# A change to a kernel

A Trainium2 kernel in Tile. Each change is traced through the code before it is run; then its result is given, and at the end why.

## The inputs

From the reference program:

~~~python
D_MODEL = 1024
BATCH = 1
SEQ = 1024
DEPTH = 2
DEC_BATCH = 1
DEC_SEQ = 32
PAST_LEN = 512
CHUNK = 64
HEAD_DIM = 64
H_A = 8
N_IDX_HEADS = 8
D_IDX = 64
TOPK_MAX = 256
T5_BUCKETS = 32
T5_MAX_DIST = 128
H_B = 8
DK_B = 64
DV_B = 64
CONV_B = 4
H_C = 8
DK_C = 32
DV_C = 64
H_D = 8
BAND_CHUNKS = 8
REL_CLIP = 128
D_FF = 2816
CONV_FF = 3
N_EVEN = (DEPTH + 1) // 2
N_ODD = DEPTH // 2
ALPHA = (2 * DEPTH) ** 0.25
BETA_INIT = (8 * DEPTH) ** -0.25
W_A = H_A * HEAD_DIM
W_B = H_B * DV_B
W_C = H_C * DV_C
W_D = H_D * HEAD_DIM
EVEN_SIZES = (W_A, W_A, W_A, N_IDX_HEADS * D_IDX, D_IDX, N_IDX_HEADS, 2 * H_B * DK_B + W_B, H_B, H_B, W_B)
ODD_SIZES = (H_C * DK_C, H_C * DK_C, W_C, H_C, H_C, W_C, 3 * W_D)
kernel_name = 'hybrid_dsa_gdn_mlstm_band_streaming_step'
~~~

The reference program's inputs, by name, type and shape:

~~~text
x_prompt: float32 [1, 1024, 1024]
x_sample: float32 [1, 32, 1024]
cache_a_k: float32 [1, 1, 512, 8, 64]
cache_a_v: float32 [1, 1, 512, 8, 64]
cache_a_kidx: float32 [1, 1, 512, 64]
state_b_s: float32 [1, 1, 8, 64, 64]
state_b_conv: float32 [1, 1, 3, 1536]
state_c_c: float32 [1, 1, 8, 32, 64]
state_c_n: float32 [1, 1, 8, 32]
state_c_m: float32 [1, 1, 8]
cache_d_k: float32 [1, 1, 512, 8, 64]
cache_d_v: float32 [1, 1, 512, 8, 64]
state_ffn_conv: float32 [2, 1, 2, 5632]
w_in_even: float32 [1, 1024, 4184]
w_out_even: float32 [1, 1024, 1024]
t5_bias: float32 [32, 8]
b_conv_w: float32 [1, 4, 1536]
b_a_log: float32 [1, 8]
b_dt_bias: float32 [1, 8]
b_norm_w: float32 [1, 64]
w_in_odd: float32 [1, 1024, 3088]
w_out_odd: float32 [1, 1024, 1024]
c_i_bias: float32 [1, 8]
c_f_bias: float32 [1, 8]
c_norm_w: float32 [1, 64]
d_rel_bias: float32 [1, 257, 8]
ln_mix_g: float32 [2, 1024]
ln_mix_b: float32 [2, 1024]
ln_ffn_g: float32 [2, 1024]
ln_ffn_b: float32 [2, 1024]
ffn_w_up: float32 [2, 1024, 5632]
ffn_conv_w: float32 [2, 3, 5632]
ffn_w_down: float32 [2, 2816, 1024]
~~~

## The kernel

This version passes the check below. Parts that the changes do not touch are left out, as marked.

~~~python
import numpy as np
from contextlib import ExitStack
import concourse.bass as bass
import concourse.tile as tile
from concourse import mybir
F32 = mybir.dt.float32
F32R = mybir.dt.float32r
I32 = mybir.dt.int32
BF16 = mybir.dt.bfloat16
U32 = mybir.dt.uint32
AF = mybir.ActivationFunctionType
ALU = mybir.AluOpType
AX = mybir.AxisListType
PSUM = bass.MemoryType.PSUM
T = 1056
# ... lines 16 to 32 left out
NG = 2
# ... lines 34 to 48 left out
class Fill:
    def __init__(self, gen):
        self.gen, self.due, self.total = gen, 0.0, 0.0
    def run(self, ns):
        self.due += ns
        while self.due > 0 and self.gen:
# ... lines 55 to 60 left out
def pipeline(units, depth, tick=lambda: None, gap=1):
    live = []
    units = iter(units)
    more = True
    since = gap
    while live or more:
# ... lines 67 to 80 left out
def streams(*parts):
    parts = [(iter(units), depth, []) for units, depth in parts]
    more = True
    while more:
        more = False
# ... lines 86 to 101 left out
class K:
# ... lines 103 to 115 left out
        one = self.const.tile([128, 128], F32, name="one")
        nc.gpsimd.memset(one, 1.0)
        self.one = one
        self.ident = self.const.tile([128, 128], F32, name="ident")
        nc.gpsimd.affine_select(self.ident, one, pattern=[[1, 128]], base=0, channel_multiplier=-1,
                                compare_op=ALU.is_equal, fill=0.0)
# ... lines 122 to 124 left out
    def split(self, hi, lo, src):
        self.nc.scalar.activation(hi, src, AF.Copy)
        self.nc.vector.tensor_tensor(lo, src, hi.bitcast(F32), op=ALU.subtract)
    def copy(self, vector, out, in_):
        if vector:
            self.nc.vector.tensor_copy(out, in_)
        else:
            self.nc.scalar.activation(out, in_, AF.Copy)
# ... lines 133 to 149 left out
    def dense(self, jobs, X, skew=0, hook=None, ahead=2, k0=0):
# ... lines 151 to 155 left out
        W, self.first = self.first, {}
        late = []
        def load(i):
            if i < len(jobs) and i not in W:
                W[i] = self.weight(jobs[i][0])
        for i in range(ahead):
            load(i)
        for it in seq:
# ... lines 164 to 170 left out
            hi, lo = W[i]
            s = slice(GR[g][0], GR[g][0] + n)
            K = hi.shape[1] // 128
            for k in range(K):
                x = X[(k + k0) // 4]
                w = slice(k * 128, k * 128 + 128)
                for q, (a, b) in enumerate(((hi, 0), (hi, 1), (lo, 0))):
                    nc.tensor.matmul(ps[:, :n], a[:, w], x[:, b, k % 4, s], start=(k == 0 and q == 0),
                                     stop=(k == K - 1 and q == 2))
                if k == K // 2 - 1:
# ... lines 181 to 184 left out
                if k % 2 == 1 and k < K - 1:
# ... lines 186 to 250 left out
    def ps(self, ring=None):
        if ring is None:
            ring = self.turn = 1 - self.turn
        return self.pa.tile([128, 512], F32, name=f"p{ring}")
# ... lines 255 to 277 left out
    def put(self, q, i, cols, src, pool=False):
# ... lines 279 to 281 left out
        else:
            o, k = [], 0
            while k < 4:
# ... lines 285 to 289 left out
        for hi, lo, x in o:
            nc.scalar.activation(hi, x, AF.Copy)
# ... lines 292 to 311 left out
    def x_few(self, row):
        x = self.tmp.tile([128, 512], F32, name="t0").rearrange("p (k t) -> p k t", t=64)
        t = self.tmp.tile([128, 512], F32, name="t1")[:, 0:256].rearrange("p (i k t) -> p i k t", k=4, t=16)
        for j in range(2):
# ... lines 316 to 319 left out
            self.nc.scalar.activation(x[:, 4 * j:4 * j + 4], p[:, :, :64], AF.Copy)
        b11, b21, b12, b22 = [x[:, 4 * j:4 * j + 4, o:o + 16] for o in (0, 32) for j in range(2)]
        for i, (a, b) in enumerate(((b12, b11), (b22, t[:, 0]), (b22, b12), (b21, t[:, 1]))):
# ... lines 323 to 325 left out
    def up(self, l, gd):
        nc, A = self.nc, self.A
        with ExitStack() as es:
# ... lines 329 to 358 left out
            def prep(e, n):
                with self.tc.high_priority(WP):
                    a = raws[e]
                    if n == 0:
                        for i, (x, y, z, op) in enumerate((("a21", "a22", None, ALU.add), ("S1", "a11", None, ALU.subtract),
# ... lines 364 to 370 left out
                    nc.scalar.activation(w[:, 0], x, AF.Copy)
# ... lines 372 to 377 left out
            def conv(m):
# ... lines 379 to 382 left out
                nc.scalar.activation(y, h[:, 0:1058], AF.Copy, scale=cw[:, m, 0:1])
# ... lines 384 to 399 left out
            W = {}
            raw(0)
            bank = {}
            for idx, (e, n) in enumerate(items):
                f, qs = seq[e]
                for j in items[idx:idx + LA]:
                    if j not in W:
                        W[j] = prep(*j)
# ... lines 408 to 416 left out
                w = W.pop((e, n))
                i = order[n][1]
                for q in qs:
                    N = NP[q]
# ... lines 421 to 427 left out
                    for k in range(4):
                        x = self.xpart(q, i, k)
                        for z, (a, b) in enumerate(((0, 0), (0, 1), (1, 0))):
# ... lines 431 to 434 left out
                    with self.tc.high_priority(EP):
                        for c, o in ranges(q, v):
                            if n in (0, 2, 3, 5):
                                nc.scalar.activation(h[:, o], ps[:, c], AF.Copy)
# ... lines 439 to 443 left out
    def down(self, l, gd, xres, after):
        nc, A = self.nc, self.A
        with ExitStack() as es:
# ... lines 447 to 452 left out
            G, Gs, W = {}, {}, {}
# ... lines 454 to 458 left out
            def load(f):
# ... lines 460 to 466 left out
                W[f] = self.weight(A["ffn_down"][l, f], WM.get(f))
            def batch(parts, first, tiles, done=None):
                ps = {}
                last = len(parts) - 1
                for x, fx in enumerate(parts):
                    for t in tiles:
                        t0, p = TT[t]
                        p = max(p, 64)
                        for h in range(2):
# ... lines 476 to 478 left out
                            for i, f in enumerate(fx):
                                o = passes(G[f][:, :, t0:t0 + p] if t < 8 else Gs[f], W[f], w)
                                for q, (a, b) in enumerate(o):
# ... lines 482 to 506 left out
    def ev_v(self, vn):
        nc = self.nc
        def evac(g, ps):
            st = self.stage.tile([128, 384], F32, name="vst")
            n = GR[g][1]
            nc.scalar.activation(st[:, :n], ps, AF.Copy)
            def late():
                pt = self.ps()
                for i, t in enumerate(GT[g]):
# ... lines 516 to 518 left out
                if g < 2:
                    vn(slice(GT[g][0], GT[g][0] + 3), slice(0, 128), v)
                else:
                    vn(slice(6, 8), slice(0, 128), v[:, 0:2])
                    vn(slice(8, 9), slice(0, 32), v[:32, 2:3])
            return late
        return evac
    def ev_copy(self, dst, scale=1.0, func=AF.Copy):
# ... lines 527 to 532 left out
    def att_jobs(self, W, wq, wk, wv, D, kout, vout):
# ... lines 534 to 536 left out
        for j in range(4):
            def evq(g, ps, j=j):
                g0, n = GR[g]
                h = self.stage.tile([128, 384], F32R, name="sh")
                l = self.stage.tile([128, 384], F32R, name="sl")
                nc.scalar.activation(h[:, :n], ps, AF.Copy, scale=-0.125)
# ... lines 543 to 546 left out
            def evk(g, ps, j=j):
# ... lines 548 to 550 left out
                l = self.stage.tile([128, 384], F32R, name="sl")
                nc.scalar.activation(st[:, :n], ps, AF.Copy)
                nc.scalar.activation(h[:, :n], ps, AF.Copy)
# ... lines 554 to 561 left out
            def vn(ts, pr, v, j=j):
                st = self.stage.tile([128, 3, 128], F32, name="vst")
                n = ts.stop - ts.start
                nc.vector.tensor_copy(st[pr, :n], v)
                nc.sync.dma_start(vout[j, pr, ts], st[pr, :n])
            jobs += [(W[wk + j], evk), (W[wq + j], evq), (W[wv + j], self.ev_v(vn))]
        return jobs
    def att_cache(self, ck, D, j):
        nc = self.nc
        if True:
            for c in range(0, 512, 256):
                st = self.stage.tile([128, 384], F32, name="vst")
                h = self.stage.tile([128, 384], F32R, name="sh")
                l = self.stage.tile([128, 384], F32R, name="sl")
# ... lines 576 to 579 left out
    def odd_mlstm(self, X, D, e1, hook):
        nc, A = self.nc, self.A
        tl = [slice(c * 128, c * 128 + p) for c, (_, p) in enumerate(TT)]
        y = self.pool("y", 1, es=e1, side="right").tile([128, 4, T], F32, name="y")
        with ExitStack() as es:
            cp = self.pool("mc", 1, es=es)
            ge = ExitStack()
            gp = self.pool("mg", 1, es=ge)
            W = A["w_odd"]
            gin = gp.tile([40, T], F32, name="gin")
            bias = cp.tile([40, 1], F32, name="gbias")
            nc.sync.dma_start(bias[0:8], A["c_ib"])
            nc.sync.dma_start(bias[32:40], A["c_fb"])
            m0 = cp.tile([8, 1], F32, name="m0")
            nc.sync.dma_start(m0, A["c_m0"])
            nw = cp.tile([128, 1], F32, name="nw")
            nc.sync.dma_start(nw, A["c_nw"])
            S = cp.tile([128, T], F32, name="S")
            wib = cp.tile([128, 2, T], F32, name="wib")
            dec = cp.tile([128, 2, 9], F32, name="dec")
            gd = self.tc.dram_tile([2, 8, T], F32, name="gd")
            qT = cp.tile([128, 2, T], F32, name="qT")
            kT = cp.tile([128, 2, T], F32, name="kT")
            va = cp.tile([128, 9, 8, 65], F32, name="va")
# ... lines 604 to 610 left out
            def vn(j):
                def f(ts, pr, v):
                    if ts.start == 0:
                        self.att_cache(A["d_ck"], D, j)
                    nc.vector.tensor_copy(va[pr, ts, 2 * j:2 * j + 2, 0:64],
                                          v.rearrange("p t (h d) -> p t h d", d=64))
                return f
            jobs = [(W[0], ev)]
            jobs += [(W[1 + j], self.ev_copy(qT[:, j])) for j in range(2)]
            jobs += [(W[3 + j], self.ev_copy(kT[:, j], 32 ** -0.5)) for j in range(2)]
            jobs += [(W[5 + j], self.ev_v(vn(j))) for j in range(4)]
            jobs += [(W[9 + j], self.ev_copy(y[:, j], 0.5, AF.Tanh)) for j in range(4)]
            main = len(jobs)
            jobs += self.att_jobs(W, 13, 17, 21, D, A["d_k_out"], A["d_v_out"])
            fill = Fill(self.dense(jobs, X, 2, hook))
            def gates():
# ... lines 627 to 629 left out
                F = gp.tile([8, T], F32, name="F")
# ... lines 631 to 638 left out
                nc.vector.tensor_tensor_scan(F, keep, e, 0.0, op0=ALU.mult, op1=ALU.add)
                a = S[0:8]
                nc.vector.tensor_tensor(a, gin[0:8], F, op=ALU.subtract)
                mp = cp.tile([8, 9], F32, name="mp")
                mo = cp.tile([8, 2], F32, name="mo")
                nc.gpsimd.memset(mp[:, 0:1], 0.0)
                nc.gpsimd.tensor_copy(mp[:, 8:9], m0)
                for c in range(9):
# ... lines 647 to 650 left out
                    nc.vector.tensor_tensor(nxt, F[:, z:z + 1], M[:, z:z + 1], op=ALU.add)
# ... lines 652 to 660 left out
                nc.vector.tensor_tensor(F, F, M, op=ALU.add)
                nc.scalar.activation(S[64:72], F, AF.Exp, scale=-1.0)
# ... lines 663 to 671 left out
            w2 = self.pool("mw", 2, es=es)
# ... lines 673 to 676 left out
            causal = cp.tile([128, 128], F32, name="causal")
# ... lines 678 to 680 left out
            diag = cp.tile([128, 4, 65], F32, name="diag")
# ... lines 682 to 688 left out
            Cs = [cp.tile([128, 2, 260], F32, name=f"C{i}") for i in range(2)]
# ... lines 690 to 695 left out
            def chunk(c):
# ... lines 697 to 699 left out
                mb = w2.tile([128, 8, 128], F32, name="mb")
# ... lines 701 to 703 left out
                gn = w2.tile([128, 72], F32, name="gn")
# ... lines 705 to 723 left out
                kn = w2.tile([128, 8, 32], F32, name="kn")
# ... lines 725 to 731 left out
                num = w2.tile([128, 8, 65], F32, name="num")
                for j in range(2):
# ... lines 734 to 739 left out
                    nc.scalar.activation(num[:L, 4 * j:4 * j + 4], p[:L, 0:260].rearrange("p (h d) -> p h d", d=65),
                                         AF.Copy)
                for j in range(2):
                    ud = w2.tile([128, 260], F32, name="ud", bufs=1)
# ... lines 744 to 747 left out
                r = w2.tile([128, 8], F32, name="r")
# ... lines 749 to 751 left out
                sq = w2.tile([128, 8, 64], F32, name="sq")
                nc.scalar.activation(sq[:L], num[:L, :, 0:64], AF.Square)
                ms = w2.tile([128, 8], F32, name="ms")
# ... lines 755 to 781 left out
    def att_head(self, D, h, q, k, kl, cuts=((0, 1568),)):
        j, r = h // 2, slice(64 * (h % 2), 64 * (h % 2) + 64)
        for a, b in cuts:
            c, cq = slice(a, b), slice(a, min(b, T))
            for i, half in enumerate((r, slice(64 - r.start, 128 - r.start))):
# ... lines 787 to 790 left out
    def attend(self, D, first, vout, cv, tiles, bias, M, fill, rest=None):
        nc = self.nc
        ab = self.ab
        V = {}
        def pair(j):
            vv = V[j] = ab.tile([128, 13, 128], F32, name="av")
            e = nc.sync if j else nc.gpsimd
            e.dma_start(vv[:, 0:8], vout[j, :, 0:8])
            e.dma_start(vv[:, 8:12], cv[j])
# ... lines 800 to 809 left out
        def unit(h, t, k0, nk, nn, q, k, kl, on, sm):
# ... lines 811 to 836 left out
            kt = [(c, min(128, nk - c)) for c in range(0, nk, 128)]
            pT = {}
            for b in range(0, len(kt), 4):
# ... lines 840 to 842 left out
                nb = kt[b:b + 4]
                nfull = len([x for x in nb if x[1] == 128])
                for a, (c, n) in enumerate(nb):
# ... lines 846 to 853 left out
            for i, (c, n) in enumerate(kt):
                nc.tensor.matmul(po[:P, 0:64], pT[i // 4][:n, i % 4, :P], V[j][:n, k0 // 128 + i, r],
                                 start=(i == 0), stop=(i == len(kt) - 1))
            self.copy(1, on[:P, t, h % 2], po[:P, 0:64])
        def units():
            ops = first
            for h in range(8):
                if h % 2 == 0:
                    on = ab.tile([128, 9, 2, 64], F32, name="on", bufs=1)
# ... lines 863 to 865 left out
                for i, (t, k0, nk, nn) in enumerate(tiles):
# ... lines 867 to 873 left out
        def finish(j, on, sm):
# ... lines 875 to 877 left out
            for t, (_, P) in enumerate(TT):
# ... lines 879 to 933 left out
    def few(self, H):
        x = self.small.tile([128, 4, 2, 2, 2, 16], F32R, name="few", bufs=1)
        for i, (_, _, t0) in enumerate(TU[8]):
# ... lines 937 to 939 left out
    def proj_y(self, w, H, xsrc, acc, wp):
        nc = self.nc
        y0, a0 = w
        W = [self.weight(x, wp if k == 3 else None) for k, x in enumerate(y0)]
        Hs = self.few(H)
        for t in ORDER:
# ... lines 946 to 953 left out
            for h in range(2):
                w_ = slice(h * 512, h * 512 + 512)
                ps = self.pmm.tile([128, 512], F32, name="mm")
                for k in range(4):
                    ab = passes(H[:, :, k, t0:t0 + p] if t < 8 else Hs[:, k], W[k], w_)
                    for i, (a, b) in enumerate(ab):
# ... lines 960 to 968 left out
        self.W = [self.weight(x, wp if k == 3 else None) for k, x in enumerate(a0)]
    def out_proj(self, H, acc, l, xres):
        nc, W = self.nc, self.W
# ... lines 972 to 978 left out
            r = rp.tile([128, 1024], F32, name="row")
# ... lines 980 to 984 left out
        for t in ORDER:
# ... lines 986 to 988 left out
            for h in range(2):
                ps = self.pmm.tile([128, 512], F32, name="mm")
                w_ = slice(h * 512, h * 512 + 512)
                for k in range(4):
                    ab = passes(H[:, :, k, t0:t0 + p] if t < 8 else Hs[:, k], W[k], w_)
                    for i, (a, b) in enumerate(ab):
# ... lines 995 to 1014 left out
    def even(self, X, D, e1, hook):
        nc, A = self.nc, self.A
        W = A["w_even"]
        if True:
            yp = self.pool("ev", 1, es=e1)
            N = yp.tile([128, 9, 64], F32, name="N")
            egl = yp.tile([128, 4, 17], F32, name="egl")
            SS = yp.tile([128, 9, 16], F32, name="SS")
            nc.gpsimd.memset(SS, 1.0)
            two = yp.tile([128, 2], F32, name="two")
# ... lines 1025 to 1033 left out
            cp = self.pool("cv", 1, es=ce, side="right")
            cw = cp.tile([128, 12, 4], F32, name="cw")
            hi0 = cp.tile([128, 12, 3], F32, name="hi0")
            ho = cp.tile([128, 12, 6], F32, name="ho")
# ... lines 1038 to 1045 left out
            S = gp.tile([104, T], F32, name="S")
            self.gates_init(gp, S)
            def ev0(g, ps):
                g0, n = GR[g]
                R = slice(96, 104)
                st = self.stage.tile([128, 384], F32, name="vst")
                nc.scalar.activation(st[0:64, :n], ps[0:64], AF.Copy)
                nc.sync.dma_start(A["a_ki_out"][:, g0:g0 + n], st[0:64, :n])
                for r in (slice(0, 64), slice(64, 128)):
                    nc.scalar.activation(ki[r, 0, g0:g0 + n], ps[0:64], AF.Copy)
                    nc.vector.tensor_tensor(ki[r, 1, g0:g0 + n], ps[0:64], ki[r, 0, g0:g0 + n].bitcast(F32),
                                            op=ALU.subtract)
                nc.scalar.activation(S[64:80, g0:g0 + n], ps[64:80], AF.Copy)
                nc.scalar.activation(S[R, g0:g0 + n], ps[R], AF.Identity, bias=self.al[R, 0:1])
            def evq(j):
                def f(g, ps):
                    if (j, g) == (2, 1):
                        self.gates(cp, gp, S, N, egl)
                    g0, n = GR[g]
                    for h in range(2):
                        r, o = slice(64 * h, 64 * h + 64), slice(64 - 64 * h, 128 - 64 * h)
                        q = qs[:, 2 * j + h, g0:g0 + n]
                        nc.scalar.activation(q[r], ps[r], AF.Copy, scale=0.125)
# ... lines 1069 to 1072 left out
            def evc(m):
                def ev(g, ps):
                    if g == 1 and m - 1 in H:
                        sums(m - 1)
                    if g == 0:
                        h = H[m] = cp.tile([128, 1062], F32, name="h", bufs=HB)
# ... lines 1079 to 1081 left out
                    if g < 2:
                        nc.scalar.activation(h[:, 3 + 384 * g:387 + 384 * g], ps, AF.Copy)
                        return
                    nc.scalar.activation(h[:, 771:1027], ps[:, :256], AF.Copy)
                    nc.scalar.activation(h[:, 1030:1062], ps[:, 256:288], AF.Copy)
# ... lines 1087 to 1089 left out
                    def tap_a(y, x, w):
                        nc.scalar.activation(y, x, AF.Copy, scale=w)
# ... lines 1092 to 1116 left out
            def sums(m):
# ... lines 1118 to 1120 left out
                for t, (t0, P) in enumerate(TT):
                    o = t0 if t < 8 else 1027
                    nc.tensor.matmul(p[:P, 2 * t:2 * t + 2], h[:, o:o + P], two, start=True, stop=True)
                for pr, ts in ((slice(0, 128), slice(0, 8)), (slice(0, 32), slice(8, 9))):
                    nc.vector.tensor_copy(SS[pr, ts, 2 * m:2 * m + 2],
                                          p[pr, 2 * ts.start:2 * ts.stop].rearrange("p (t a) -> p t a", a=2))
            def evz(j):
                def ev(g, ps):
                    g0, n = GR[g]
                    nc.scalar.activation(Y["y"][:, j, g0:g0 + n], ps, AF.Copy)
# ... lines 1131 to 1141 left out
            jobs = [(W[0], ev0)] + [(W[1 + j], evq(j)) for j in range(4)]
            first = len(jobs)
            att = self.att_jobs(W, 25, 21, 29, D, A["a_k_out"], A["a_v_out"])
            jobs += att + [(W[5 + m], evc(m)) for m in range(12)]
            conv = len(jobs)
            jobs += [(W[17 + j][:, 0:512], evz(j)) for j in range(4)]
# ... lines 1148 to 1163 left out
            with ExitStack() as te:
                tp = self.pool("tk", 2, es=te, side="right")
                fts = None
                for i, _ in enumerate(self.topk(ip, tp, sc)):
                    if fts is None and sums_done:
                        fts = self.factors(fp, cp, N, SS)
# ... lines 1170 to 1174 left out
            fts = fts or self.factors(fp, cp, N, SS)
            ce.close()
            rest = self.dense([(W[17 + j][:, 512:1024], evz2(j)) for j in range(4)], X, k0=4)
            with ExitStack() as e2:
                ma, first = self.gdn(N, fts, gcs, egl, y, e2, D, rest)
            self.stages.close()
            return y, ma, first
    def gates_init(self, gp, S):
        nc, A = self.nc, self.A
        R = slice(96, 104)
        nc.gpsimd.memset(S, 0.0)
    def gates(self, cp, gp, S, N, egl):
        nc, A = self.nc, self.A
        R = slice(96, 104)
        al = self.al
        t2 = cp.tile([128, 1062], F32, name="h", bufs=HB)[:, :T]
        gc = cp.tile([128, 1062], F32, name="h", bufs=HB)[:, :T]
        keep = cp.tile([128, 1062], F32, name="h", bufs=HB)[:, :T]
        nc.gpsimd.memset(keep[96:128], 1.0)
        nc.gpsimd.memset(keep[96:128, 0:T:64], 0.0)
        a = S[R]
        e = t2[R]
# ... lines 1197 to 1200 left out
        nc.scalar.activation(al[R, 1:2], al[R, 1:2], AF.Exp)
        nc.vector.tensor_scalar(e, e, al[R, 1:2], -1.0, op0=ALU.mult, op1=ALU.mult)
        nc.vector.tensor_tensor_scan(gc[R], keep[R], e, 0.0, op0=ALU.mult, op1=ALU.add)
        nc.sync.dma_start(self.gcd, gc[R])
        last = gp.tile([128, 17], F32, name="last")
        nc.vector.tensor_copy(last[R, 0:16], gc[R, 63:1024:64])
        nc.vector.tensor_copy(last[R, 16:17], gc[R, T - 1:T])
        nc.vector.tensor_tensor(S[R, 0:1024].rearrange("p (c t) -> p c t", t=64),
                                last[R, 0:16, None].to_broadcast([8, 16, 64]),
                                gc[R, 0:1024].rearrange("p (c t) -> p c t", t=64), op=ALU.subtract)
        nc.vector.tensor_tensor(S[R, 1024:T], last[R, 16:17].to_broadcast([8, 32]), gc[R, 1024:T],
                                op=ALU.subtract)
        nc.scalar.activation(last[R], last[R], AF.Exp)
        gl = self.tc.dram_tile([8, 17], F32, name="gl")
        nc.sync.dma_start(gl, last[R])
# ... lines 1216 to 1219 left out
        for t, (t0, P) in enumerate(TT):
            p = self.ps()
            nc.tensor.transpose(p[:P, 0:104], S[:, t0:t0 + P], self.ident[0:104, 0:104])
            nc.tensor.transpose(p[:P, 128:136], gc[R, t0:t0 + P], self.ident[R, R])
# ... lines 1224 to 1265 left out
    def topk(self, ip, tp, sc):
# ... lines 1267 to 1290 left out
        nc.vector.memset(thr, 0.0)
        for i in range(n):
            count(i, ALU.is_ge)
            yield
        nc.vector.tensor_tensor(m, cnt, kc, op=ALU.is_ge)
        nc.vector.tensor_scalar(pref, m, 31, None, op0=ALU.logical_shift_left)
        nc.vector.tensor_scalar(xr, pref, 31, None, op0=ALU.arith_shift_right)
        nc.vector.tensor_scalar(xr, xr, 0x7fffffff, -1, op0=ALU.bitwise_and, op1=ALU.bitwise_xor)
        nc.vector.tensor_scalar(xn, xr, -2147483648, None, op0=ALU.bitwise_xor)
        for b in range(30, -1, -1):
            v = slice(nv, n)
            nc.vector.scalar_tensor_tensor(neg.bitcast(I32)[:, v], pref[:, v], 1 << b, xn[:, v], op0=ALU.bitwise_or,
                                           op1=ALU.bitwise_xor)
            for i in range(nv, n):
                signs(i)
            v = slice(0, nv)
            nc.vector.scalar_tensor_tensor(thr.bitcast(I32)[:, v], pref[:, v], 1 << b, xr[:, v], op0=ALU.bitwise_or,
                                           op1=ALU.bitwise_xor)
            for i in range(nv):
                count(i, ALU.is_ge)
            nc.vector.tensor_tensor(m, cnt, k2, op=ALU.is_ge)
            nc.vector.scalar_tensor_tensor(pref, m, b, pref, op0=ALU.logical_shift_left, op1=ALU.bitwise_or)
            yield
        v = slice(nv, n)
        lo, hi, c2 = [ip.tile([128, n], I32, name=f"j{i}") for i in range(3)]
        nc.vector.tensor_scalar(lo[:, v], pref[:, v], 0xffff, None, op0=ALU.bitwise_and)
        nc.vector.tensor_scalar(hi[:, v], pref[:, v], 16, 0xffff, op0=ALU.logical_shift_right, op1=ALU.bitwise_and)
        nc.vector.tensor_scalar(lo[:, v], lo[:, v], 1, None, op0=ALU.add)
        nc.vector.tensor_scalar(c2[:, v], lo[:, v], 16, None, op0=ALU.logical_shift_right)
        nc.vector.tensor_tensor(hi[:, v], hi[:, v], c2[:, v], op=ALU.add)
        nc.vector.tensor_scalar(lo[:, v], lo[:, v], 0xffff, None, op0=ALU.bitwise_and)
        nc.vector.scalar_tensor_tensor(hi[:, v], hi[:, v], 16, lo[:, v], op0=ALU.logical_shift_left,
                                       op1=ALU.bitwise_or)
        nc.vector.tensor_tensor(thr.bitcast(I32)[:, v], hi[:, v], xr[:, v], op=ALU.bitwise_xor)
        for i in range(nv, n):
            count(i, ALU.is_ge)
        nc.vector.tensor_tensor(m[:, v], cnt[:, v], kc[:, v], op=ALU.is_ge)
        nc.vector.tensor_scalar(m[:, v], m[:, v], 31, 31, op0=ALU.logical_shift_left, op1=ALU.arith_shift_right)
        nc.vector.tensor_tensor(hi[:, v], hi[:, v], pref[:, v], op=ALU.bitwise_xor)
        nc.vector.tensor_tensor(hi[:, v], hi[:, v], m[:, v], op=ALU.bitwise_and)
        nc.vector.tensor_tensor(pref[:, v], pref[:, v], hi[:, v], op=ALU.bitwise_xor)
        nc.vector.tensor_tensor(thr.bitcast(I32), pref, xr, op=ALU.bitwise_xor)
        yield
        for i in range(n):
            count(i, ALU.is_gt)
            yield
        nc.vector.tensor_tensor(cnt, kc, cnt, op=ALU.subtract)
        for i, t in enumerate(SEL):
            s, nk = sc[t]
            P = TT[t][1]
            th = thr[:P, i:i + 1]
            eq = tp.tile([128, 1024], F32, name="eq", bufs=1)[:P, :nk]
            cs = tp.tile([128, 1024], F32, name="cs", bufs=1)[:P, :nk]
            mk = tp.tile([128, 1024], BF16, name="jk")[:P, :nk]
            nc.vector.tensor_scalar(eq, s[:P], th, None, op0=ALU.is_equal)
            nc.vector.tensor_tensor_scan(cs, eq, eq, 0.0, op0=ALU.add, op1=ALU.max)
            nc.vector.scalar_tensor_tensor(eq, cs, cnt[:P, i:i + 1], eq, op0=ALU.is_le, op1=ALU.mult)
            nc.vector.scalar_tensor_tensor(eq, s[:P], th, eq, op0=ALU.is_gt, op1=ALU.add)
            nc.vector.tensor_scalar(mk, eq, 1.0, -1e30, op0=ALU.subtract, op1=ALU.mult)
            if t < 8:
                nc.vector.memset(mk[0:64, nk - 64:nk], 1e30)
            nc.sync.dma_start(self.msd[t, :P, :nk], mk)
            yield
    def gdn_constants(self, cp):
        nc, A = self.nc, self.A
        cm = cp.tile([128, 4, 128], F32, name="cm")
        nc.sync.dma_start(cm, A["gmask"])
        nw = cp.tile([128, 1], F32, name="nw")
        nc.sync.dma_start(nw, A["b_nw"])
        nc.vector.tensor_scalar(nw, nw, 0.5, None, op0=ALU.mult)
        Ss = [cp.tile([128, 4, 128], F32, name=f"S{i}") for i in range(2)]
        nc.gpsimd.memset(Ss[0], 0.0)
        nc.gpsimd.memset(Ss[1], 0.0)
        for h in range(2):
            nc.sync.dma_start(Ss[1][64 * h:64 * h + 64, :, 64 * h:64 * h + 64], A["b_s0"][64 * h:64 * h + 64])
        b8 = cp.tile([128, 2, 8, 32], F32, name="b8")
        return cm, nw, Ss, b8
    def factors(self, cp, hp, N, SS):
        nc, A = self.nc, self.A
        F = self.wraw.tile([128, 1024], F32, name="wraw")
# ... lines 1371 to 1376 stand in the diff
        nc.gpsimd.dma_start(sel, A["sel"])
        rs = self.rsqrt(SS.rearrange("p t h -> p (t h)"), 144, 128, 4e-6).rearrange("p (t h) -> p t h", h=16)
        nc.vector.tensor_copy(F[:, :, 0:8], rs[:, :, 8:16])
        nc.vector.tensor_scalar(F[:, :, 32:40], rs[:, :, 0:8], 0.125, None, op0=ALU.mult)
        nc.vector.tensor_tensor(F[:, :, 64:72], rs[:, :, 8:16], N[:, :, 40:48], op=ALU.mult)
# ... lines 1382 to 1387 stand in the diff
            nc.vector.tensor_tensor(F[:, :, b + 8:b + 16], x, hi.bitcast(F32), op=ALU.subtract)
            nc.vector.tensor_copy(x, hi.bitcast(F32))
        nc.gpsimd.memset(FT[96:128].bitcast(F32), 0.0)
        for g in range(3):
            p = self.ps()
            for i, t in enumerate(GT[g]):
# ... lines 1394 to 1400 stand in the diff
        cm, nw, Ss, b8 = const
        w2 = self.pool("gw", 2, es=es)
        w1 = self.pool("g1", 1, es=es)
        b = tp.tile([128, 16, 8, 64], F32, name="T")
        Ds, Bs = [[b[:, 8 * i + t] for t in range(8)] + [b8[:, i]] for i in range(2)]
        dA, dZ = self.gda, self.gdz
        first = []
        def full(x):
# ... lines 1409 to 1415 stand in the diff
            return ap[:, :, None].to_broadcast([ap.shape[0], ap.shape[1], n])
        m = 4 // NG
        def heads(ap):
            return ap[:, 0:128 * m].rearrange("p (h d) -> p h d", d=64)
        def hd(ap):
            return ap.rearrange("p (h d) -> p h d", h=8)
        def factor(i, sl):
            r = slice(32 * i, 32 * i + 32)
            p = self.ps().rearrange("p (j t) -> p j t", t=128)
            for j in range(4):
                nc.tensor.matmul(p[:, j, :sl.stop - sl.start], sel[r, j], FT[r, sl], start=True, stop=True,
                                 tile_position=(32 * i, 0))
            return p
        def chunks(L):
            return [slice(c, c + min(64, L)) for c in range(0, L, 64)]
        def products(u, t):
            t0, L = TT[t]
            n = min(64, L)
            sl = slice(t0, t0 + L)
            D, B = Ds[t][:L, :, :n], Bs[t][:L, :, :n]
            cv = self.wraw.tile([128, 8, 128], F32, name="wraw")
            nc.sync.dma_start(cv[:, :, :L], self.cvd[0:8, :, sl].rearrange("m p t -> p m t"))
            for r in chunks(L):
                nc.sync.dma_start(Ds[t][r, :, :n], self.gcd[None, :, t0 + r.start:t0 + r.stop].broadcast_to([n, 8, n]))
            yield
            for i, c in ((0, 4), (1, 0)):
                nc.vector.tensor_tensor(cv[:, c:c + 4, :L], cv[:, c:c + 4, :L], factor(i, sl)[:, :, :L], op=ALU.mult)
            E[0].tensor_tensor(D, D, bc(N[:L, t, 16:24], n), op=ALU.subtract)
            nc.scalar.activation(D, D, AF.Abs)
            yield
            nc.scalar.activation(D, D, AF.Exp, scale=-1.0)
            E[1].tensor_tensor(B, D, cm[:L, None, 0, :n].to_broadcast([L, 8, n]), op=ALU.mult)
            yield
            E[2].tensor_tensor(D, D, bc(N[:L, t, 40:48], n), op=ALU.mult)
            yield
            for a in range(2):
                p = self.ps()
                pv = p.rearrange("p (h k t) -> p h k t", h=4, k=2)
                r = slice(64 * a, 64 * a + 64)
                for j in range(4):
                    for c in chunks(L):
                        nc.tensor.matmul(pv[c, j, :, :n], cv[r, 4 + j, c], cv[r, j::4, c], start=True, stop=True)
                hs = slice(a, 8, 2)
                nc.vector.tensor_tensor(D[:, hs], D[:, hs], pv[:L, :, 1, :n], op=ALU.mult)
                nc.vector.tensor_tensor(B[:, hs], B[:, hs], pv[:L, :, 0, :n], op=ALU.mult)
                yield
            for r in chunks(L):
                nc.sync.dma_start(full(dA[u])[r, :, r], Ds[t][r, :, :n])
            done1.add(u)
        def substitution(us):
            while not done1.issuperset(us):
# ... lines 1467 to 1473 stand in the diff
                nc.sync.dma_start(Z[64 * (i % 2):64 * (i % 2) + 64, i // 2], blocks(dA[u]))
            nc.sync.dma_start(Tz, A["eye16"][:, None].broadcast_to([128, n, 16, 16]))
            yield
            yield
            for i in range(1, 16):
                pr = w1.tile([128, 2, 16, 16], F32, name="pr")
                nc.vector.tensor_tensor(pr[:, :n, 0:i, 0:i], Tz[:, :, 0:i, 0:i].rearrange("p n j c -> p n c j"),
                                        Z[:, :, i:i + 1, 0:i].to_broadcast([128, n, i, i]), op=ALU.mult)
# ... lines 1482 to 1487 stand in the diff
                m = len(us) // 2
                nc.sync.dma_start(dZ[i, us[0]:us[0] + 2 * m].rearrange("(n s) m x -> (s m) n x", s=2), z[:, :m])
                if len(us) % 2:
                    nc.sync.dma_start(dZ[i, us[-1]], z[0:64, m])
            done2.update(us)
        def inverse(u, t):
            while u not in done2 or len(done1) < 7:
                yield
            L = TT[t][1]
            n = min(64, L)
            D = Ds[t]
            c16 = w2.tile([128, 2, 8, 16], F32, name="c16")
            for i in range(2):
                nc.sync.dma_start(c16[:, i], dZ[i, u].rearrange("(h b) (i j) -> (b i) h j", b=8, j=16))
            am = w2.tile([128, 2, 4, 128], F32, name="am")
            levels = (0, 1) if L == 128 else (0,)
            def cut(l, q):
                h = slice(4 * q, 4 * q + 4)
                nc.gpsimd.tensor_tensor(am[:L, q, :, :L].rearrange("p h (c t) -> p h c t", t=n),
                                        D[:L, h, None, :n].to_broadcast([L, 4, L // n, n]),
                                        cm[:L, None, 1 + l, :L].rearrange("p x (c t) -> p x c t", t=n)
                                        .to_broadcast([L, 4, L // n, n]), op=ALU.mult)
            cut(0, 0)
            cut(0, 1)
            yield
            yield
            while len(half) < u:
                yield
            Tl, Rl = [self.wsp.tile([128, 8, 128], F32, name="wlo") for i in range(2)]
            for i, x in enumerate((Tl, Rl)):
                nc.gpsimd.tensor_tensor(x[:L, :, :L].rearrange("p h (b j) -> p h b j", j=16),
                                        c16[:L, i, :, None].to_broadcast([L, 8, L // 16, 16]),
                                        cm[:L, None, 3, :L].rearrange("p x (b j) -> p x b j", j=16)
                                        .to_broadcast([L, 8, L // 16, 16]), op=ALU.mult)
            yield
            for l in levels:
                last = l == levels[-1]
                R = None if last else self.wraw.tile([128, 8, 128], F32, name="wraw")
                T32 = None if last else self.wsp.tile([128, 8, 128], F32, name="whi")
                Y = w2.tile([128, 2, 4, 128], F32, name="Y")
                for q in range(2):
                    p = self.ps().rearrange("p (h t) -> p h t", t=128)
                    for h in range(4):
                        nc.tensor.matmul(p[:L, h, :L], am[:L, q, h, :L], Rl[:L, 4 * q + h, :L], start=True, stop=True)
                    nc.scalar.activation(Y[:L, q, :, :L], p[:L, :, :L], AF.Copy)
                    yield
                if not last:
                    cut(1, 0)
                    cut(1, 1)
                for q in range(2):
                    hq = slice(4 * q, 4 * q + 4)
                    p = self.ps().rearrange("p (h t) -> p h t", t=128)
                    for h in range(4):
                        nc.tensor.matmul(p[:L, h, :L], Tl[:L, 4 * q + h, :L], Y[:L, q, h, :L], start=True, stop=True)
                    if last:
                        for r in chunks(L):
                            nc.vector.tensor_tensor(D[r, hq, :n], Rl[r, hq, r], p[r, :, r], op=ALU.add)
                    else:
                        nc.vector.tensor_tensor(R[:L, hq, :L], Rl[:L, hq, :L], p[:L, :, :L], op=ALU.add)
                        p = self.ps().rearrange("p (h t) -> p h t", t=128)
                        for h in range(4):
                            nc.tensor.transpose(p[:L, h, :L], R[:L, 4 * q + h, :L], self.ident[:L, :L])
                        self.copy(TV, T32[:L, hq, :L], p[:L, :, :L])
                    yield
                Rl, Tl = R, T32
                half.add(u)
            done3.add(u)
        def unit(u, t):
            t0, L = TT[t]
            sl = slice(t0, t0 + L)
            R, B = Ds[t], Bs[t]
            while u not in done2 or len(prep) < u or len(done4) < u - 1:
                yield
            cv = w1.tile([128, 12, 128], F32, name="cv")
            nc.sync.dma_start(cv[:, :, :L], self.cvd[:, :, sl].rearrange("m p t -> p m t"))
# ... lines 1563 to 1568 stand in the diff
            yield
            def natural(i):
                p = self.ps()
# ... lines 1572 to 1593 stand in the diff
            for p_ in range(2 if t < 8 else 1):
                Lc = min(64, L)
# ... lines 1596 to 1602 stand in the diff
                    for j in range(m):
# ... lines 1604 to 1620 stand in the diff
                    h0 = 2 * m * g
                    for h in range(2 * m):
                        o = 64 * (h % 2)
                        nc.tensor.matmul(U[o:o + 64, (h // 2) * 64:(h // 2) * 64 + 64], kt[r, h0 + h], vn[r, h0 + h],
                                         start=True, stop=True)
                    for a in range(2):
# ... lines 1627 to 1632 stand in the diff
                    nc.scalar.activation(on[ro, h0:h0 + 2 * m], heads(W[g][ro]), AF.Copy)
                yield
            done4.add(u)
            if u == AU:
                ma = self.t_tile()
                first.extend((ma, self.att_first(AD, ma)))
            rr = slice(0, 128) if t < 8 else slice(64, 64 + L)
            sq = self.wsp.tile([128, 16, 64], F32, name="whi")[:, 0:8]
            nc.scalar.activation(sq[rr], on[rr], AF.Square)
            ms = w2.tile([128, 8], F32, name="ms")
            if t == 8:
                nc.vector.memset(ms, 0.0)
            nc.vector.tensor_reduce(ms[rr], sq[rr], axis=AX.X, op=ALU.add)
            rs = self.rsqrt(ms, 8, 128, 1e-6, 1 / 64, nc.gpsimd)
            yield
            nc.gpsimd.tensor_tensor(on[rr], on[rr], bc(rs[rr], 64), op=ALU.mult)
            for _ in range(OY):
                yield
            p = self.ps()
            pv = p.rearrange("p (j t) -> p j t", t=128)
            for j in range(4):
                nc.tensor.transpose(pv[:, j, rr], on[rr, 2 * j:2 * j + 2], self.ident[rr, rr])
            for a in range(2 if t < 8 else 1):
                s1 = slice(t0 + 64 * a, t0 + 64 * a + min(64, L))
                ro = slice(64 - 64 * a, 64 - 64 * a + min(64, L))
                nc.vector.scalar_tensor_tensor(y[:, :, s1], y[:, :, s1], nw, pv[:, :, ro], op0=ALU.mult, op1=ALU.mult)
        U = (8, 0, 1, 2, 3, 4, 5, 6, 7)
        streams(((rest,), 1), ((products(u, t) for u, t in enumerate(U)), 2),
                ((substitution(us) for us in ((0, 1), (2, 3, 4), (5, 6, 7, 8))), 1),
                ((inverse(u, t) for u, t in enumerate(U)), 2),
                ((unit(u, t) for u, t in enumerate(U)), 3))
        for i in range(2):
            for h in range(2):
                nc.sync.dma_start(A["b_s_out"][i, 64 * h:64 * h + 64], Ss[i][64 * h:64 * h + 64, :, 64 * h:64 * h + 64])
        return first
    def dsa(self, D, first, M, fill):
        nc, A = self.nc, self.A
        with ExitStack() as es:
            bp, get = self.load_bias(es, "a", A["a_far"])
            get(0)
            off, o = [], 0
            for t in range(8):
                off.append(o)
                o += 128 * (t + 1)
            sel = bp.tile([128, o], BF16, name="sel")
            sels = bp.tile([32, 544], BF16, name="sels")
            for t in range(2):
                nk = 128 * (t + 1)
                s = sel[:, off[t]:off[t] + nk]
                nc.gpsimd.memset(s, 0.0)
                nc.gpsimd.memset(s[0:64, nk - 64:nk], 1e30)
            def masks(ts):
                for t in ts:
                    nk = 128 * (t + 1)
                    nc.gpsimd.dma_start(sel[:, off[t]:off[t] + nk], self.msd[t, :, 0:nk])
            masks((2, 3))
            def rest():
                masks(range(4, 8))
                nc.gpsimd.dma_start(sels, self.msd[8, 0:32, 0:544])
            self.ab = self.pool("ab", 2, es=es)
            tiles = [(t, 0, 128 * (t + 1), 256 if t else 128) for t in range(8)] + [(8, 1024, 544, 288)]
            def bias(t, h, c, n):
                P = TT[t][1]
                s = (sels if t == 8 else sel[:, off[t]:off[t] + 128 * (t + 1)])
                if c is not None:
                    return s[:, c:c + n]
                b, bs = get(h // 2)
                x = self.ab.tile([128, 288], F32, name="cb")
                (nc.vector if h == 0 and t < CB else nc.gpsimd).tensor_tensor(
                    x[:P, :n], s[:, s.shape[1] - n:], bs[:, h % 2] if t == 8 else b[:, h % 2, 256 - n:], op=ALU.add)
                return x[:P, :n]
            self.attend(D, first, A["a_v_out"], A["a_cv"], tiles, bias, M, fill, rest)
def load_x(k, X):
    nc = k.nc
    with ExitStack() as es:
        k.al = k.const.tile([128, 2], F32, name="al")
        nc.sync.dma_start(k.al[96:104, 0:1], k.A["b_dt"])
        nc.sync.dma_start(k.al[96:104, 1:2], k.A["b_al"])
        xp = k.pool("xraw", 8, es=es)
        for g, (g0, n) in enumerate(GR):
# ... lines 1713 to 1719 left out
def prep(I):
# ... lines 1721 to 1778 left out
    sel = np.zeros((4, 32, 4, 2, 64), np.float32)
    for h in range(8):
        sel[:, [h, h + 8], h // 2, h % 2] = 1
    D["sel"] = sel.reshape(128, 4, 128)
# ... lines 1783 to 1796 left out
def build(tc, A, layers=(0, 1), final=None):
    with ExitStack() as es:
        k = K(tc, A, es)
# ... lines 1800 to 1854 left out
def finish(O):
# ... lines 1856 to 1863 left out
    bc = O["b_conv_out"].reshape(128, 12, 2, 3).transpose(2, 3, 1, 0).reshape(2, 3, 1536)
# ... lines 1865 to 1868 left out
    out = (y[None, :1024], y[None, 1024:], ak[None, None, :1024], ak[None, None, 1024:],
           av[None, None, :1024], av[None, None, 1024:], ki[None, None, :1024], ki[None, None, 1024:],
           bs[0][None, None], bs[1][None, None], bc[0][None, None], bc[1][None, None],
# ... lines 1872 to 1890 left out
~~~

## The check

Each version is built for the chip and then run in the instruction-level simulator with its race detector on. The run must end, and the outputs must be finite and agree with the reference within bounds. A version can fail by a data race, a semaphore race, a deadlock, NaN or inf, wrong values, a read of memory that it has not written, or a refusal by the build. The simulator fills memory that was never written with NaN and refuses most reads of bytes that still belong to an earlier tile. Tile gives a tile its slot at its first write; tiles of one tag take their slots in the order in which the code first writes them, while other ready work may be reordered; a deadlock over slots is found when the kernel is built.

## Change 1, to the kernel above

~~~diff
--- before.py
+++ after.py
@@ -1371,6 +1371,7 @@
         nc.gpsimd.memset(F, 0.0)
         F = F[:, 0:1008].rearrange("p (t c) -> p t c", c=112)
         f3 = cp.tile([128, 9, 8], F32, name="f3")
+        f2 = cp.tile([128, 9, 8], F32, name="f2")
         f3r = cp.tile([128, 9, 8], F32R, name="f3r")
         FT = cp.tile([128, T], F32R, name="FT")
         sel = cp.tile([128, 4, 128], F32R, name="sel")
@@ -1382,6 +1383,7 @@
         for a, b in ((64, 64), (32, 96)):
             nc.vector.tensor_tensor(F[:, :, b:b + 8], F[:, :, a:a + 8], N[:, :, 24:32], op=ALU.mult)
         nc.vector.tensor_tensor(f3, rs[:, :, 8:16], N[:, :, 32:40], op=ALU.mult)
+        nc.vector.tensor_copy(f2, F[:, :, 64:72])
         for b in range(0, 128, 32):
             x, hi = F[:, :, b:b + 8], f3r
             nc.scalar.activation(hi, x, AF.Copy)
@@ -1394,7 +1396,7 @@
                 P = TT[t][1]
                 nc.tensor.transpose(p[0:112, i * 128:i * 128 + P], F[:P, t], self.ident[:P, :P])
             nc.scalar.activation(FT[0:112, GR[g][0]:GR[g][0] + GR[g][1]], p[0:112, 0:GR[g][1]], AF.Copy)
-        return f3, FT, sel
+        return f2, f3, FT, sel
     def gdn(self, N, fts, const, egl, y, es, AD, rest):
         nc, A = self.nc, self.A
         tp = self.tp
@@ -1409,7 +1411,7 @@
             return x.rearrange("(h s) -> h s", h=8)[:, 0:16384].rearrange("h (p c) -> p h c", c=128)
         def blocks(x):
             return x.rearrange("(m s) -> m s", s=2064)[:, 0:2048].rearrange("m (i c) -> m i c", c=128)[:, :, 0:16]
-        f3, FT, sel = fts
+        f2, f3, FT, sel = fts
         E = [getattr(nc, {"g": "gpsimd", "v": "vector"}[x]) for x in PE_]
         done1, done2, half, prep, done3, done4 = [set() for _ in range(6)]
         def bc(ap, n):
@@ -1467,7 +1469,7 @@
                 yield
             yield
             n = (len(us) + 1) // 2
-            Z, Tz, Rz = [w1.tile([128, 2, 16, 16], F32, name=x)[:, :n] for x in ("Z", "Tz", "Rz")]
+            Z, Tz = [w1.tile([128, 2, 16, 16], F32, name=x)[:, :n] for x in ("Z", "Tz")]
             if len(us) % 2:
                 nc.gpsimd.memset(Z[64:128, n - 1], 0.0)
             for i, u in enumerate(us):
@@ -1482,6 +1484,7 @@
                 nc.vector.tensor_reduce(Tz[:, :, i, 0:i], pr[:, :n, 0:i, 0:i], axis=AX.X, op=ALU.add)
                 if i % 3 == 0:
                     yield
+            Rz = w1.tile([128, 2, 16, 16], F32, name="pr")[:, :n]
             nc.scalar.activation(Rz, Tz.rearrange("p n i c -> p n c i"), AF.Copy)
             for i, z in enumerate((Tz, Rz)):
                 z = z.rearrange("p n i c -> p n (i c)")
@@ -1563,6 +1566,8 @@
             x4 = w2.tile([128, 4, 256], F32, name="x4")
             bv = w2.tile([128, 8, 64], F32, name="bv")
             kt = w2.tile([128, 8, 64], F32, name="kt")
+            kb = w1.tile([128, 8, 64], F32, name="kb")
+            u0 = w2.tile([128, 8, 64], F32, name="w")
             if L < 128:
                 nc.gpsimd.memset(x4, 0.0)
             yield
@@ -1572,22 +1577,35 @@
                 for j in range(4):
                     nc.tensor.transpose(p[:L, j * 128:j * 128 + 128], cv[:, i + j, :L], self.ident)
                 return hd(p[:L])
-            nc.vector.tensor_tensor(kt[:L], natural(4), bc(f3[:L, t], 64), op=ALU.mult)
+            p = natural(4)
+            nc.vector.tensor_tensor(kt[:L], p, bc(f3[:L, t], 64), op=ALU.mult)
+            nc.vector.tensor_tensor(kb[:L], p, bc(f2[:L, t], 64), op=ALU.mult)
             yield
             nc.vector.tensor_tensor(bv[:L], natural(8), bc(N[:L, t, 48:56], 64), op=ALU.mult)
             yield
-            p = factor(2, sl)
+            nc.vector.tensor_tensor(x4[:, :, 64:64 + L], cv[:, 0:4, :L], factor(3, sl)[:, :, :L], op=ALU.mult)
+            yield
+            while u not in done3:
+                yield
+            K = self.ps().rearrange("p (j a t) -> p j a t", a=2, t=64)
+            for h in range(8):
+                o = 64 * (h % 2)
+                for a, r in enumerate(chunks(L)):
+                    n = r.stop - r.start
+                    nc.tensor.matmul(K[o:o + 64, h // 2, a, :n], kb[r, h], R[r, h, :n], start=True, stop=True)
             if L < 128:
-                nc.vector.tensor_tensor(x4[:, :, 0:L], cv[:, 4:8, :L], p[:, :, :L], op=ALU.mult)
+                nc.scalar.activation(x4[:, :, 0:L], K[:, :, 0, :L], AF.Copy)
             else:
-                nc.vector.tensor_tensor(x4.rearrange("p j (a t) -> p j a t", t=64)[:, :, 0:4:3],
-                                        cv[:, 4:8].rearrange("p j (a t) -> p j a t", t=64),
-                                        p.rearrange("p j (a t) -> p j a t", t=64), op=ALU.mult)
-            yield
-            nc.vector.tensor_tensor(x4[:, :, 64:64 + L], cv[:, 0:4, :L], factor(3, sl)[:, :, :L], op=ALU.mult)
+                nc.scalar.activation(x4.rearrange("p j (a t) -> p j a t", t=64)[:, :, 0:4:3], K, AF.Copy)
+            yield
+            V = self.ps()
+            for h in range(8):
+                for r in chunks(L):
+                    nc.tensor.matmul(V[r, h * 64:h * 64 + 64], R[r, h, :r.stop - r.start], bv[r, h], start=True, stop=True)
+            nc.scalar.activation(u0[:L], hd(V[:L]), AF.Copy)
             prep.add(u)
             yield
-            while u not in done3 or len(done4) < u:
+            while len(done4) < u:
                 yield
             S = Ss[t // 8]
             on = w2.tile([128, 8, 64], F32, name="on")
@@ -1596,7 +1614,7 @@
                 r = slice(64 * p_, 64 * p_ + Lc)
                 ro = slice(64 - 64 * p_, 64 - 64 * p_ + Lc)
                 c = 2 * t + p_
-                w, vn = [w2.tile([128, 8, 64], F32, name=x) for x in ("w", "vn")]
+                vn = w2.tile([128, 8, 64], F32, name="vn")
                 W = {}
                 for g in range(NG):
                     W[g] = self.ps()
@@ -1604,17 +1622,9 @@
                         nc.tensor.matmul(W[g][:, j * 128:j * 128 + 128], x4[:, m * g + j, 128 * p_:128 * p_ + 128],
                                          S[:, m * g + j], start=(j == 0), stop=False, skip_group_check=True)
                     hs = slice(2 * m * g, 2 * m * g + 2 * m)
-                    nc.vector.tensor_tensor(w[r, hs], bv[r, hs], heads(W[g][r]), op=ALU.add)
+                    nc.vector.tensor_tensor(vn[r, hs], u0[r, hs], heads(W[g][r]), op=ALU.add)
                     for j in range(m * g, m * g + m):
                         nc.scalar.activation(S[:, j], S[:, j], AF.Copy, scale=egl[:, j, c:c + 1])
-                yield
-                for g in range(NG):
-                    V = self.ps()
-                    hs = slice(2 * m * g, 2 * m * g + 2 * m)
-                    for h in range(2 * m):
-                        nc.tensor.matmul(V[r, h * 64:h * 64 + 64], R[r, hs.start + h, :Lc], w[r, hs.start + h],
-                                         start=True, stop=True)
-                    nc.scalar.activation(vn[r, hs], heads(V[r]), AF.Copy)
                 yield
                 for g in range(NG):
                     U = self.ps()
@@ -1627,6 +1637,9 @@
                         ra = slice(64 * a, 64 * a + 64)
                         x = S[ra, m * g:m * g + m, 64 * a:64 * a + 64]
                         nc.vector.tensor_tensor(x, x, U[ra, 0:64 * m].rearrange("p (j d) -> p j d", d=64), op=ALU.add)
+                yield
+                for g in range(NG):
+                    h0 = 2 * m * g
                     for h in range(2 * m):
                         nc.tensor.matmul(W[g][ro, h * 64:h * 64 + 64], B[r, h0 + h, :Lc], vn[r, h0 + h], start=False,
                                          stop=(h == 2 * m - 1), skip_group_check=True)
~~~

### Trace

1. Hunks in order.
- a. `factors`: new SBUF tile `f2` [128,9,8] F32 in `cp`, 288 bytes per partition.
- b. `tensor_copy(f2, F[:, :, 64:72])` on VectorE, before the hi/lo loop.
- c, d. `f2` is returned and unpacked.
- e. `Rz` leaves the allocation line; tag "Rz" disappears from `w1`.
- f. `Rz` is allocated after the loop under tag "pr" in `w1` (bufs 1).
- g. New `kb` (`w1`, tag "kb") and `u0` (`w2`, tag "w"), both [128,8,64] F32.
- h. `kb` is written from `natural(4)`; `factor(2)` goes; new PSUM tiles `K` and `V` from `self.ps()`; the `done3` wait moves earlier.
- i. The per-chunk `w` tile goes.
- j. `vn = u0 + W[g][r]`; the per-group `V` block goes.
- k. The `B` matmuls into `W[g][ro]` move to a second loop after a `yield`.

2. Does `f2` hold the right factor? `F[:, :, 64:72]` is first `rs * N[40:48]`, then multiplied in place by `N[24:32]` for `(64, 64)`. The copy follows and precedes `tensor_copy(x, hi...)`, so it takes the unsplit value, which the old `factor(2)` rebuilt as hi plus lo. `F` was fully memset. Tile orders this read and the later overwrite from the access history. For t=8 only `f2[:32, 8]` is read, the same rows that fed the `F[:P, t]` transpose.

3. Algebra. Old: `w = bv + (k*f2)·S`, `vn = R^T w`, with `R[r, h, :Lc]` as lhsT. New: `K[d, i] = sum_j kb[j, d] R[j, i]`, so the `W` matmul yields `R^T (kb·S)` on rows `r`, and `u0 = R^T bv`. The sum equals the old `vn`. `kb` comes from `natural(4)`, the transpose of `cv[:, 4:8]`, the slices the old line scaled. Values match up to rounding.

4. Layout of `K`: [128, 4, 2, 64], 512 columns, one bank. Head h lands on partitions `64*(h%2)`, columns `128*(h//2) + 64*a`. The copy sends a=0 to `x4` columns 0:64 and a=1 to 192:256, as `0:4:3` did before. With p_=0 the lhsT columns 0:128 put the k part on rows 0:64, which is `r`. With p_=1 columns 128:256 put it on rows 64:128, again `r`. For L=32, `K[:, :, 0, :32]` is written on all 128 partitions by h=0..7, and only that is read.

5. Do the `K` matmuls collide in their bank? For t<8, `chunks(128)` gives `r` = 0:64 and 64:128. The issue sequence is:
- h=0, a=0: operands `kb[0:64, 0]`, `R[0:64, 0]`; output partitions 0:64, columns 0:64.
- h=0, a=1: operands `kb[64:128, 0]`, `R[64:128, 0]`; output partitions 0:64, columns 64:128.
- h=1: the same two, output partitions 64:128.
- h=7, a=1: rows 64:128, output partitions 64:128, columns 448:512.

The Trainium skill, "TensorE: Matmul & The Clock Gate", states that the row tile follows the operands' start partition and that matmuls on different row groups run concurrently, starting a few nanoseconds apart. So a=0 is row tile 0 and a=1 is row tile 64, adjacent on the TensorE queue, both writing quadrants 0 and 1 of one bank. The Trainium skill, "PSUM — Partial Sum Buffer", states that different row tiles may not access one bank at once, that software must synchronise them, and that such writes into one bank and quadrant raised the collision error at 4 or more columns. These write 64 columns, and disjoint columns do not help. Tile gives two TensorE instructions queue order only, which does not cover different row tiles. No wait or other instruction stands between the two matmuls. This is a PSUM bank conflict in every unit with t<8.

6. When is it first reached? `U` starts with t=8, L=32: `chunks(32)` is the single slice 0:32, so all eight matmuls share row tile 0 and u=0 is clean. Unit u=1 (t=0) is the first conflict.

7. The new `V` matmuls alternate row tiles too: `R[0:64]` writes `V[0:64]`, `R[64:128]` writes `V[64:128]`. Each row tile keeps its own quadrants, 0-1 against 2-3, so no bank-and-quadrant is shared. The PSUM page also quotes the vendor's rule per whole bank, under which this loop would offend as well; that would be the same class of fault, after `K`. Each matmul has `start=True, stop=True`, so cleared bits harm nothing. `u0[:L]` reads only rows written.

8. Tag "pr" for `Rz`. The fifteenth `pr` is last read by `tensor_reduce` at i=15; `Rz` is written next and takes the slot once that read is done. The next `substitution` writes its first `pr` after the `dZ` DMAs release `Rz`; those DMAs need only `Tz` and `Rz`. Depth 1 keeps the calls sequential, so no cycle forms.

9. Tag "kb", one slot. Its last reader is now `K`, after the `done3` wait. Unit u+1 starts only when `len(prep) >= u+1`, and `prep.add(u)` follows `K` and `V`, so every reader of `kb`(u) is traced before `kb`(u+1) is written. `inverse` waits on `done2`, `done1` and `half`, never on `prep`, so the generators advance.

10. Tag "w", two slots. `u0`(u) lives until the chunks of unit u end. Unit u+2 starts only when `len(done4) >= u+1`, so `u0`(u) is finished by then. At most two are live.

11. The extra `yield` in hunk k keeps `W[0]` and `W[1]` live one round longer, across the `U` allocations and those of other streams. The removed block held the same tiles across its own `yield`, so the number of rounds is unchanged: three before, three after. The depth of `self.pa` is left out, so slot pressure cannot be counted. The removed block carried the dependency `w` to `V` to `vn`; `vn` is now written directly and Tile orders its readers. The `B` matmuls still accumulate on bits set by the `W` matmuls in a tile nobody else writes.

12. Legality and space. The `kb` and `vn` instructions each take one PSUM input; in `vn`, output and `u0` start on the same partition. Growth is 2048 plus 288 bytes, less 2048 for "Rz", so it is small.

13. Weighing. Values, first writes and tag rotation close. The fault that remains is the pair of `K` matmuls from row tiles 0 and 64 writing the same quadrants of one bank back to back, fixed by the loop order and so present on every schedule from u=1. A slot deadlock in `self.pa` is only possible and rests on unseen lines. The forecast is a PSUM bank conflict reported as a race.

Verdict before the run: it fails with a data race (chance of passing: 17 in 100).

### Result

The version failed with a data race.

~~~text
PsumBankConflict: PSUM bank conflict (core 0): PE WRITE(p1_5880) and the earlier PE WRITE(p1_5880) both use PSUM bank 2, partitions 0-31, and nothing orders them: the earlier instruction is PE instruction #3040 and engine PE is only synchronized with PE instructions through #3031. PSUM collision: two Tensor Engine matmuls from different row tiles (stationary operands at SBUF partitions 0 and 64, tiling mode 64x64) write the same PSUM bank quadrant (partitions 0-63 and 0-63) without ordering. The PE array runs different row tiles of one tiling mode concurrently; on trn2 this is NRT error 1004 (PSUM_COLLISION) at 4 or more fp32 columns per matmul and silently wrong sums at 1-2 columns.
Prior Instruction I-5881 :  PE Matmult wait:S[DVE_49]>=843 out=[dt.float32@p1_5880_set:[[512, 64], [1, 64]]] in=[dt.float32@T_4800_set:[[8192, 64], [1, 64]], dt.float32@kb_5655_set:[[512, 64], [1, 64]]] start_tensor_calc=True stop_tensor_calc=True tile_size=(64, 64) tile_position=(0, 0) 
Current Instruction I-5882 :  PE Matmult wait:S[DVE_49]>=845 out=[dt.float32@p1_5880_set+64:[[512, 64], [1, 64]]] in=[dt.float32@T_4800_set+524288:[[8192, 64], [1, 64]], dt.float32@kb_5655_set+32768:[[512, 64], [1, 64]]] start_tensor_calc=True stop_tensor_calc=True tile_size=(64, 64) tile_position=(64, 0) 
~~~

## Trying a fix

Step 5 already found this fault. I-5881 (tile_position (0, 0), `kb` rows from 0) and I-5882 ((64, 0), `kb` offset 32768) are its a=0 and a=1 matmuls into `p1_5880`, PSUM bank 2. Here each row tile of `K` gets its own PSUM tile; `V` of step 7 gets the same split.

~~~diff
--- before.py
+++ after.py
@@ -1588,20 +1588,17 @@
             while u not in done3:
                 yield
-            K = self.ps().rearrange("p (j a t) -> p j a t", a=2, t=64)
-            for h in range(8):
-                o = 64 * (h % 2)
-                for a, r in enumerate(chunks(L)):
-                    n = r.stop - r.start
-                    nc.tensor.matmul(K[o:o + 64, h // 2, a, :n], kb[r, h], R[r, h, :n], start=True, stop=True)
-            if L < 128:
-                nc.scalar.activation(x4[:, :, 0:L], K[:, :, 0, :L], AF.Copy)
-            else:
-                nc.scalar.activation(x4.rearrange("p j (a t) -> p j a t", t=64)[:, :, 0:4:3], K, AF.Copy)
-            yield
-            V = self.ps()
-            for h in range(8):
-                for r in chunks(L):
+            for a, r in enumerate(chunks(L)):
+                n = r.stop - r.start
+                K = self.ps().rearrange("p (j t) -> p j t", t=128)
+                for h in range(8):
+                    o = 64 * (h % 2)
+                    nc.tensor.matmul(K[o:o + 64, h // 2, :n], kb[r, h], R[r, h, :n], start=True, stop=True)
+                nc.scalar.activation(x4[:, :, 192 * a:192 * a + n], K[:, :, :n], AF.Copy)
+            yield
+            for r in chunks(L):
+                V = self.ps()
+                for h in range(8):
                     nc.tensor.matmul(V[r, h * 64:h * 64 + 64], R[r, h, :r.stop - r.start], bv[r, h], start=True, stop=True)
-            nc.scalar.activation(u0[:L], hd(V[:L]), AF.Copy)
+                nc.scalar.activation(u0[r], hd(V[r]), AF.Copy)
             prep.add(u)
             yield
~~~

Each bank now receives matmuls from one row tile only, as the `U` tiles do, and reuse of a bank waits for the copy out of it. `192 * a` reproduces columns 0:64 and 192:256, and 0:32 for L=32. A full unit draws two more PSUM tiles, but consecutive calls alternate rings and each tile is read before the next draw, so a slot deadlock is unlikely. A hidden second fault, in values or slots, remains the main risk. Chance of passing: 83 in 100.

The patched version passed the check.

The pass confirms the patch as a whole; it was not run on a chip. It cures the fault: the two row tiles now write separate `K` tiles. The change's aim stays; a full unit gives up the single copy out of `K` and out of `V` for two each. The need of the `V` split is unproven. The forecast's "slot deadlock is unlikely" rested on the left-out depth of `self.pa`; the build found none.

## Why change 1 failed

The deciding rule is from the Trainium skill, "PSUM — Partial Sum Buffer": different row tiles may not write one bank together without software synchronisation, and such writes into one bank and quadrant raised the collision error from 4 columns, so a chip would be harmed too. Before the change, `factor(2, sl)` read one row group, and the `V` tile of each chunk took operands from its single `r`.

The trace in hindsight. Step 5 decided it, naming the pair that the message reports. One phrase there is false: "No wait or other instruction stands between the two matmuls". I-5882 carries `wait:S[DVE_49]>=845` against 843 for I-5881. That wait is on VectorE and does not order the two TensorE writes.

Step 7's doubt on `V` stays open: the first run stopped at `K`, and the patched version splits `V` as well. Step 11 rested on the left-out depth of `self.pa`; the build of the patched version found no slot deadlock, with two more tiles drawn per full unit. Step 6's first unit, u=1, is borne out: the message shows 64 rows, which excludes t=8, and I-5881 reads `T_4800_set` at offset 0, which is `Ds[0]`, so t=0.

To carry over. When new matmuls take operands from different start partitions, such as 0:64 and 64:128, list the output partitions of each: two row tiles that write the same quadrant of one PSUM bank can collide, even on disjoint columns, unless something makes the later write wait until the earlier one has finished. Queue order on TensorE does not do that.
